# A change to a kernel

A Trainium2 kernel in raw Bass. Each change is traced through the code before it is run; then its result is given, and at the end why.

## The inputs

From the reference program:

~~~python
D_MODEL = 1024
BATCH = 1
SEQ = 2048
DEPTH = 1
CHUNK = 64
HEAD_DIM = 64
SB_WIDTH = D_MODEL // 2
N_SB_HEADS = SB_WIDTH // HEAD_DIM
POOL_WINDOWS = (2, 4, 8, 16)
N_POOL_GROUPS = len(POOL_WINDOWS)
POOL_WIDTH = D_MODEL // 2
POOL_GROUP_DIM = POOL_WIDTH // N_POOL_GROUPS
N_BRANCHES = 2
MIX_PROJ_WIDTH = 3 * SB_WIDTH + POOL_WIDTH + N_BRANCHES * D_MODEL
Q_BLOCK = 128
N_EXPERT_GROUPS = 4
EXPERTS_PER_GROUP = 8
N_EXPERTS = N_EXPERT_GROUPS * EXPERTS_PER_GROUP
TOP_K_INNER = 2
D_EXPERT = D_MODEL // 2
MOE_BLOCK = 256
N_MOD = 6
EPS = 1e-6
kernel_name = 'hybrid_stickbreak_pool_hmoe_block'
_drawn_inputs = setup_inputs
def setup_inputs(seed: int = 0) -> dict:
    key = jax.random.key(seed)
    ks = jax.random.split(key, 20)
    f32 = jnp.float32
    def nrm(k, shape, scale):
        return jax.random.normal(k, shape, f32) * scale
    L = DEPTH
    return {
        'x': nrm(ks[0], (BATCH, SEQ, D_MODEL), 1.0),
        'c': nrm(ks[1], (BATCH, D_MODEL), 1.0),
        'norm1_g': 1.0 + nrm(ks[2], (L, D_MODEL), 0.05),
        'norm2_g': 1.0 + nrm(ks[3], (L, D_MODEL), 0.05),
        'w_ada': nrm(ks[4], (L, D_MODEL, N_MOD * D_MODEL), 0.5 * D_MODEL ** -0.5),
        'b_ada': nrm(ks[5], (L, N_MOD * D_MODEL), 0.01),
        'w_in': nrm(ks[6], (L, D_MODEL, MIX_PROJ_WIDTH), D_MODEL ** -0.5),
        'pool_w': nrm(ks[7], (L, N_POOL_GROUPS, POOL_GROUP_DIM, POOL_GROUP_DIM), POOL_GROUP_DIM ** -0.5),
        'pool_scale': 1.0 + nrm(ks[8], (L, POOL_WIDTH), 0.1),
        'w_branch_sb': nrm(ks[9], (L, SB_WIDTH, D_MODEL), SB_WIDTH ** -0.5),
        'w_branch_pool': nrm(ks[10], (L, POOL_WIDTH, D_MODEL), POOL_WIDTH ** -0.5),
        'w_out': nrm(ks[11], (L, D_MODEL, D_MODEL), D_MODEL ** -0.5),
        'w_route_group': nrm(ks[12], (L, D_MODEL, N_EXPERT_GROUPS), D_MODEL ** -0.5),
        'b_route_group': nrm(ks[13], (L, N_EXPERT_GROUPS), 0.01),
        'w_route_expert': nrm(ks[14], (L, N_EXPERT_GROUPS, D_MODEL, EXPERTS_PER_GROUP), D_MODEL ** -0.5),
        'b_route_expert': nrm(ks[15], (L, N_EXPERT_GROUPS, EXPERTS_PER_GROUP), 0.01),
        'w_exp_gate': nrm(ks[16], (L, N_EXPERTS, D_MODEL, D_EXPERT), D_MODEL ** -0.5),
        'w_exp_up': nrm(ks[17], (L, N_EXPERTS, D_MODEL, D_EXPERT), D_MODEL ** -0.5),
        'w_exp_down': nrm(ks[18], (L, N_EXPERTS, D_EXPERT, D_MODEL), D_EXPERT ** -0.5),
        'norm_f_g': 1.0 + nrm(ks[19], (D_MODEL,), 0.05),
    }
def setup_inputs(seed=0):
    import zlib
    import numpy as np
    out = dict(_drawn_inputs(seed))
    spreads = {}
    factors = {'norm1_g': 4.256,
     'norm2_g': 3.151,
     'b_ada': 4.518,
     'pool_scale': 3.355,
     'b_route_group': 8.0,
     'b_route_expert': 8.0}
    for name, (base, spread) in spreads.items():
        noise = np.random.default_rng([zlib.crc32(name.encode()), seed]).standard_normal(out[name].shape)
        drawn = base * np.exp(spread * noise) if base else spread * noise
        out[name] = __import__('jax').numpy.asarray(drawn.astype(out[name].dtype))
    for name, factor in factors.items():
        out[name] = (out[name] * factor).astype(out[name].dtype)
    return out
~~~

## The kernel

This version passes the check below. Parts that the changes do not touch are left out, as marked.

~~~python
from contextlib import ExitStack
import concourse.bass as bass
from concourse import mybir
ALU = mybir.AluOpType
ACT = mybir.ActivationFunctionType
AX_X = mybir.AxisListType.X
F32 = mybir.dt.float32
I32 = mybir.dt.int32
U32 = mybir.dt.uint32
F32R = mybir.dt.float32r
ds = bass.ds
P = 128
SEQ, D = 2048, 1024
KD = D // P
TILES = SEQ // P
BANK = 512
HD = 64
SBW = D // 2
PAIRS = SBW // P
POOLW = D // 2
GROUPS = 4
WINDOWS = (2, 4, 8, 16)
PAD = 16
# ... lines 24 to 29 left out
K_OFF, V_OFF, P_OFF, GS_OFF, GP_OFF = SBW, 2 * SBW, 3 * SBW, 3 * SBW + POOLW, 3 * SBW + POOLW + D
class Scope:
# ... lines 32 to 34 left out
    def sb(self, name, shape, dt=F32):
        return self.stack.enter_context(self.nc.sbuf_tensor(f"{self.tag}_{name}", shape, dt))
    def ps(self, name, shape, dt=F32):
        return self.stack.enter_context(self.nc.psum_tensor(f"{self.tag}_{name}", shape, dt))
    def sem(self, name):
        handle = self.stack.enter_context(self.nc.semaphore(f"{self.tag}_{name}"))
        self.numbers.append(handle.num)
        return handle
    def sems(self, name, n):
        return [self.sem(f"{name}{k}") for k in range(n)]
def clear_phase(nc):
    numbers = sorted(Scope.numbers)
    first, end = numbers[0], numbers[-1] + 1
    assert numbers == list(range(first, end))
# ... lines 49 to 79 left out
def modulation_phase(nc, ins, const, mod1, c_act):
    N = 2 * D // BANK
    with ExitStack() as stack:
        s = Scope(nc, stack, "ada")
# ... lines 84 to 88 left out
        w_loaded = s.sems("w_loaded", N)
# ... lines 90 to 92 left out
        w_ada = ins["w_ada"][0].rearrange("(p k) n -> p k n", k=KD)
        block = stack.enter_context(nc.Block())
        @block.sync
        def _(sp):
            for n in range(N):
                sp.dma_start(w[:, n], w_ada[:, :, n * BANK:(n + 1) * BANK]).then_inc(w_loaded[n], 16)
            sp.dma_start(mod1[:], ins["b_ada"][0:1, 0:2 * D].partition_broadcast(P)).then_inc(b_loaded, 16)
# ... lines 100 to 114 left out
        def _(dve):
            dve.wait_ge(sig_done, 1)
            dve.tensor_tensor(c_act[:], c_col[:], c_sig[:], ALU.mult).then_inc(act_done, 1)
            dve.wait_ge(act_done, 1)
            for k in range(KD):
                dve.tensor_scalar(c_wide[:, k], const["ones"][:], c_act[:, k:k + 1], None, ALU.mult).then_inc(wide_done, 1)
            dve.wait_ge(b_loaded, 16)
            for n in range(N):
                dve.wait_ge(product_done, n + 1)
                part = mod1[:, n * BANK:(n + 1) * BANK]
                dve.tensor_tensor(part, part, out[:, n], ALU.add).then_inc(added, 1)
            dve.wait_ge(added, N)
            dve.wait_ge(g_loaded, 16)
            scale = mod1[:, D:2 * D]
            dve.scalar_tensor_tensor(scale, scale, 1.0, g[:], ALU.add, ALU.mult).then_inc(scaled, 1)
            dve.wait_ge(scaled, 1)
def front_phase(nc, ins, const, mod1, c_act, mod2, gate2, hT, opT_dram):
    CHUNKS, TC = SEQ // BANK, BANK // P
    RING = 3
    L = BANK + PAD
    with ExitStack() as stack:
        s = Scope(nc, stack, "fr")
        PARTS = ("high", "low")
# ... lines 138 to 144 stand in the diff
        pT = s.sb("pT", [P, 2, GROUPS, L])
        sums, mean, inv = s.sb("sums", [P, 2, L]), s.sb("mean", [P, 2, BANK]), s.sb("inv", [P, PAD])
# ... lines 147 to 153 stand in the diff
        piece_high, piece_low, piece_used = s.sem("piece_high"), s.sem("piece_low"), s.sem("piece_used")
        pT_done, filled, sums_done, mean_done = s.sem("pT_done"), s.sem("filled"), s.sem("sums_done"), s.sem("mean_done")
        map_done, opT_done = s.sem("map_done"), s.sem("opT_done")
# ... lines 157 to 165 stand in the diff
        w_ada = ins["w_ada"][0].rearrange("(p k) n -> p k n", k=KD)
# ... lines 167 to 173 stand in the diff
                        project(i - 1, q)
                    if i < CHUNKS and norm:
# ... lines 176 to 181 stand in the diff
                    project_end(i - 1)
                if 0 <= i - 2 < CHUNKS and pool_end:
                    pool_end(i - 2)
        def behind(work):
            return {"pool": lambda i, q: work(i, q - 2) if q >= 2 else None,
                    "pool_end": lambda i: [work(i, g) for g in (GROUPS - 2, GROUPS - 1)]}
        def tokens(i):
            c = CHUNKS - 1 - i
            return slice(c * BANK, (c + 1) * BANK)
        @block.sync
        def _(sp):
            def load_x(n):
                if n >= 2:
                    sp.wait_ge(scaled, n - 1)
# ... lines 196 to 227 stand in the diff
        def _(pe):
            def turn(n):
                pe.wait_ge(h_done, n + 1)
                if n:
                    pe.wait_ge(hT_done, n)
                for k in range(KD):
                    mm = pe.transpose(turned[:, k * P:(k + 1) * P], h[:, n % 2, k * P:(k + 1) * P], const["ident"][:])
                mm.then_inc(turn_done, 1)
            def project(i, q):
                if i == 0 and q == 0:
                    pe.wait_ge(w_low, GROUPS)
                if i and q == 0:
                    pe.wait_ge(pT_done, i * (GROUPS + 1) - 1)
                for k in (2 * q, 2 * q + 1):
                    n = i * KD + k
                    pe.wait_ge(piece_low, n + 1)
                    for g in range(GROUPS):
                        for a, b in ((0, 0), (0, 1), (1, 0)):
                            mm = pe.matmul(proj[:, g], w[a][:, g, k], piece[b][:, n % RING],
                                           start=(k == 0 and a + b == 0), stop=(k == KD - 1 and a == 1))
                    mm.then_inc(piece_used, 1)
            def pool(i, q):
                if q:
                    map_group(i, q - 1)
                if i == CHUNKS - 1:
                    for n in (2 * q, 2 * q + 1):
                        if n == 0:
                            pe.wait_ge(mac_dve, TILES * DVE_STEPS)
                            pe.wait_ge(mac_pool, TILES * POOL_STEPS)
# ... lines 257 to 261 left out
            def map_group(i, g):
                n = i * GROUPS + g
                if n == 0:
                    pe.wait_ge(small_loaded, 32)
# ... lines 266 to 269 left out
            schedule(norm=turn, project=project, pool=pool, pool_end=lambda i: map_group(i, GROUPS - 1))
        @block.scalar
        def _(act):
            def square(n):
                act.wait_ge(x_loaded[n % 2], 16 * (n // 2 + 1))
                if n >= 2:
                    act.wait_ge(rstd_done, n - 1)
                act.activation(junk[:], x[:, n % 2], ACT.Square, accum_out=ssq[:, n % 2:n % 2 + 1]).then_inc(ssq_done, 1)
                act.wait_ge(ssq_done, n + 1)
                act.activation(rms[:, n % 2:n % 2 + 1], ssq[:, n % 2:n % 2 + 1], ACT.Sqrt, bias=const["eps"][:],
                               scale=1.0 / D).then_inc(rms_done, 1)
            def norm(n):
# ... lines 282 to 289 stand in the diff
            def project(i, q):
                act.wait_ge(hT_done, (i + 1) * TC)
                for k in (2 * q, 2 * q + 1):
                    n = i * KD + k
                    if n >= RING:
                        act.wait_ge(piece_used, n - RING + 1)
                    act.copy(piece[0][:, n % RING], hT[:, k, tokens(i)]).then_inc(piece_high, 1)
            def take(i):
                act.wait_ge(piece_used, (i + 1) * KD)
                if i >= 2:
                    act.wait_ge(mean_done, (i - 1) * GROUPS)
                for g in range(GROUPS):
                    act.copy(pT[:, i % 2, g, 0:BANK], proj[:, g]).then_inc(pT_done, 1)
                if i:
                    act.wait_ge(pT_done, i * (GROUPS + 1) - 1)
                    act.copy(pT[:, i % 2, :, BANK:L], pT[:, 1 - i % 2, :, 0:PAD]).then_inc(pT_done, 1)
            def finish(i, g):
                n = i * GROUPS + g
                if n == 0:
                    act.wait_ge(small_loaded, 32)
                if n >= 2:
                    act.wait_ge(stored[n % 2], 16 * (n // 2))
# ... lines 312 to 314 left out
                act.dma_start(opT_dram[g * P:(g + 1) * P, tokens(i)], opT[:, n % 2]).then_inc(stored[n % 2], 16)
            def follow(i, q):
                if q >= 2:
                    finish(i, q - 2)
                if i == CHUNKS - 1:
                    for n in (2 * q, 2 * q + 1):
                        act.wait_ge(mod_summed, n + 1)
                        act.copy(rest(n * BANK, BANK), turned[:, (n % 2) * BANK:(n % 2 + 1) * BANK]).then_inc(mod_done, 1)
            square(0)
            schedule(norm=norm, project=project, project_end=take, project_first=True, pool=follow,
                     pool_end=behind(finish)["pool_end"])
            act.wait_ge(hT_done, TILES)
            for u in range(2):
                act.wait_ge(stored[u], 8 * CHUNKS * GROUPS)
        @block.gpsimd
        def _(pool):
            pool.memset(mod2[:], 0.0).then_inc(zeroed, 1)
            pool.memset(gate2[:], 0.0).then_inc(zeroed, 1)
            pool.memset(pT[:, 0, :, BANK:L], 0.0).then_inc(filled, 1)
            for j in range(PAD):
                pool.memset(inv[:, j:j + 1], 1.0 / (PAD - j)).then_inc(filled, 1)
            pool.wait_ge(bias_loaded, 32)
            steps = 0
            def add(out, a, b, op=ALU.add):
                nonlocal steps
                steps += 1
# ... lines 341 to 348 stand in the diff
                    half //= 2
                part = rest((2 * n + 1) * ADA, ADA)
                add(part, part, slot[:, 0])
        @block.vector
        def _(dve):
            done = 0
            def chained(ins_):
                nonlocal done
                done += 1
                ins_.then_inc(sums_done, 1)
                dve.wait_ge(sums_done, done)
            def low(out, source, high, sem):
                dve.tensor_tensor(out, source, high.bitcast(F32), ALU.subtract).then_inc(sem, 1)
            def norm(n):
                u = n % 2
                dve.wait_ge(rms_done, n + 1)
                dve.reciprocal(rstd[:, u:u + 1], rms[:, u:u + 1]).then_inc(rstd_done, 1)
                dve.wait_ge(rstd_done, n + 1)
                if n >= 2:
                    dve.wait_ge(turn_done, n - 1)
                dve.scalar_tensor_tensor(h[:, u], x[:, u], rstd[:, u:u + 1], scale, ALU.mult, ALU.mult).then_inc(scaled, 1)
# ... lines 370 to 389 stand in the diff
                    dve.wait_ge(piece_high, n + 1)
                    low(piece[1][:, n % RING], hT[:, k, tokens(i)], piece[0][:, n % RING], piece_low)
            def means(i, g):
                n = i * GROUPS + g
                width = WINDOWS[g]
                if n == 0:
                    dve.wait_ge(filled, 1 + PAD)
                if g == 0:
                    dve.wait_ge(pT_done, (i + 1) * (GROUPS + 1) - 1)
                if n:
                    dve.wait_ge(mean_done, n)
                p = pT[:, i % 2, g]
                src, length = p, L
                for level in range(g + 1):
                    out = sums[:, level % 2]
                    length -= 1 << level
                    chained(dve.tensor_tensor(out[:, 0:length], src[:, 0:length], src[:, 1 << level:length + (1 << level)], ALU.add))
                    src = out
                if n >= 2:
                    dve.wait_ge(map_done, n - 1)
                m = mean[:, n % 2]
                whole = BANK - (width - 1 if i == 0 else 0)
                op = dve.scalar_tensor_tensor(m[:, 0:whole], src[:, 0:whole], 1.0 / width, p[:, 0:whole], ALU.mult, ALU.subtract)
                if i == 0:
                    chained(op)
                    chained(dve.tensor_tensor(m[:, whole:BANK], src[:, whole:BANK], inv[:, PAD - (width - 1):PAD], ALU.mult))
# ... lines 416 to 424 stand in the diff
            dve.scalar_tensor_tensor(scale2, scale2, 1.0, g2, ALU.add, ALU.mult).then_inc(scale2_done, 1)
            dve.wait_ge(scale2_done, 1)
def attention_phase(nc, ins, const, hT, o_dram, w_loaded):
    CHUNK = BANK // P
    CHUNKS = SEQ // BANK
    RING = 3
    steps = []
    for q in range(TILES):
        for k in range(q, TILES, CHUNK):
            steps.append((q, k, min(CHUNK, TILES - k), k == q, k + CHUNK >= TILES))
    N = len(steps)
    PIECES = CHUNKS * KD
    last_step = {q: n for n, (q, _, _, _, last) in enumerate(steps) if last}
    PIECES_AT = (24, 27, 30)
    with ExitStack() as stack:
        s = Scope(nc, stack, "att")
        PARTS = ("high", "low")
        raw = s.sb("raw", [P, KD, P])
        w = [s.sb(f"w_{part}", [P, 3, KD, P], F32R) for part in PARTS]
        piece = [s.sb(f"piece_{part}", [P, RING, BANK], F32R) for part in PARTS]
# ... lines 445 to 458 left out
        w0_loaded, w_high, w_low, v_pad = s.sem("w0_loaded"), s.sem("w_high"), s.sem("w_low"), s.sem("v_pad")
# ... lines 460 to 464 left out
        o_done, o_stored = s.sem("o_done"), s.sems("o_stored", 2)
        w_in = ins["w_in"][0].rearrange("(k p) n -> p k n", p=P)
        block = stack.enter_context(nc.Block())
        def at(g, n, h):
# ... lines 469 to 473 left out
        def _(pool):
            with pool.Fori(1, PAIRS) as g:
                for j, off in enumerate((0, K_OFF, V_OFF)):
                    pool.wait_ge(w_low, g * 3 + j)
                    pool.dma_start(raw[:], w_in[:, :, ds(g * P + off, P)]).then_inc(w_loaded, 16)
# ... lines 479 to 481 left out
                    pool.tensor_copy(w[0][:, j], raw[:]).then_inc(w_high, 1)
                    pool.wait_ge(w_high, g * 3 + (j + 1))
                    pool.tensor_tensor(w[1][:, j], raw[:], w[0][:, j].bitcast(F32), ALU.subtract).then_inc(w_low, 1)
        @block.tensor
        def _(pe):
            pe.sem_inc(piece_used, RING)
            pe.wait_ge(v_pad, 1)
            with pe.Fori(0, PAIRS) as g:
                pe.wait_ge(w_low, g * 3 + 3)
                def turn_dv(c):
                    pe.wait_ge(dvT_done, g * CHUNKS + (c + 1))
                    if c >= 2:
                        pe.wait_ge(dv_done, g * CHUNKS + (c - 1))
# ... lines 495 to 497 left out
                for c in range(CHUNKS):
                    if c >= 2:
                        pe.wait_ge(high_done, g * (7 * CHUNKS) + 7 * (c - 1))
                        pe.wait_ge(low_done, g * (4 * CHUNKS) + 4 * (c - 1))
# ... lines 502 to 513 left out
                pe.wait_ge(high_done, g * (7 * CHUNKS) + 7 * (CHUNKS - 1))
                pe.wait_ge(low_done, g * (4 * CHUNKS) + 4 * (CHUNKS - 1))
                def scores(n):
                    q, k, m, _, _ = steps[n]
                    for h in range(2):
                        if n >= 2:
                            pe.wait_ge(stay_done, at(g, n - 2, h))
# ... lines 521 to 523 left out
                def turn(n):
                    m = steps[n][2]
                    for h in range(2):
                        pe.wait_ge(prod_done, at(g, n, h))
                        if n >= 1:
                            pe.wait_ge(prodT_done, at(g, n - 1, h))
# ... lines 530 to 533 left out
                def weigh(n):
                    q, k, m, first, last = steps[n]
                    for h in range(2):
                        if first and q:
                            pe.wait_ge(o_done, g * TILES + (q + 1))
                        pe.wait_ge(prodT_done, at(g, n, h))
# ... lines 540 to 547 left out
                pe.wait_ge(high_done, g * (7 * CHUNKS) + 7 * CHUNKS)
                pe.wait_ge(low_done, g * (4 * CHUNKS) + 4 * CHUNKS)
                turn_dv(CHUNKS - 2)
                turn_dv(CHUNKS - 1)
                pe.wait_ge(dv_done, g * CHUNKS + CHUNKS)
# ... lines 553 to 559 left out
        def projections(eng, g, split_piece, take):
# ... lines 561 to 564 left out
            take(g, CHUNKS - 1)
# ... lines 566 to 568 left out
        def _(act):
            def split_piece(g, n):
                act.wait_ge(piece_used, g * PIECES + (n + 1))
                act.copy(piece[0][:, n % RING], columns(n)).then_inc(piece_high, 1)
            def take(g, c):
# ... lines 574 to 576 left out
                for h in range(2):
                    act.copy(q_sides[h][side(h), tokens], q_bank[side(h)]).then_inc(high_done, 1)
                for h in range(2):
                    act.copy(k_twice[h][side(h), tokens], k_bank[side(h)]).then_inc(high_done, 1)
                for h in range(2):
                    act.copy(k_twice[h][side(h, other=True), tokens], k_bank[side(h)]).then_inc(high_done, 1)
                act.copy(vT[:, tokens], v_bank).then_inc(high_done, 1)
                if c >= 2:
                    copy_dv(g, c - 2)
            def copy_dv(g, c):
                act.wait_ge(dv_turned, g * CHUNKS + (c + 1))
                act.copy(dv[:, c * CHUNK:(c + 1) * CHUNK].rearrange("p t n -> p (t n)"), acc[:, c % 2]).then_inc(dv_done, 1)
            for j, off in enumerate((0, K_OFF, V_OFF)):
                if j:
                    act.wait_ge(w_low, j)
                act.dma_start(raw[:], w_in[:, :, off:off + P]).then_inc(w0_loaded, 16)
                act.wait_ge(w0_loaded, 16 * (j + 1))
                act.copy(w[0][:, j], raw[:]).then_inc(w_high, 1)
            for n in range(RING):
                split_piece(0, n)
            with act.Fori(0, PAIRS) as g:
                projections(act, g, split_piece, take)
                def stays(n):
                    m = steps[n][2]
                    for h in range(2):
                        act.wait_ge(z_done, at(g, n, h))
                        if n >= 2:
                            act.wait_ge(prod_done, at(g, n - 2, h))
# ... lines 605 to 607 left out
                copy_dv(g, CHUNKS - 2)
                copy_dv(g, CHUNKS - 1)
                for n in range(N):
# ... lines 611 to 616 left out
                    for h in range(2):
                        act.wait_ge(turn_done, at(g, n, h))
                        if n >= 2:
                            act.wait_ge(pv_done, at(g, n - 2, h))
                        act.copy(prodT[n % 2][h][:, 0:m * P], turned[:, h, 0:m * P]).then_inc(prodT_done, 1)
        @block.vector
        def _(dve):
            def low(out, source, high):
                return dve.tensor_tensor(out, source, high.bitcast(F32), ALU.subtract)
            def split_piece(g, n):
                dve.wait_ge(piece_high, g * PIECES + (n + 1))
                low(piece[1][:, n % RING], columns(n), piece[0][:, n % RING]).then_inc(piece_low, 1)
            def take(g, c):
                tokens = slice(c * BANK, (c + 1) * BANK)
                q_bank, k_bank, _ = banks[c % 2]
                dve.wait_ge(high_done, g * (7 * CHUNKS) + (7 * c + 2))
                for h in range(2):
                    low(q_sides[h][side(h, other=True), tokens], q_bank[side(h)], q_sides[h][side(h), tokens]).then_inc(low_done, 1)
                dve.wait_ge(high_done, g * (7 * CHUNKS) + (7 * c + 6))
                for h in range(2):
                    low(k_low[side(h), tokens], k_bank[side(h)], k_twice[h][side(h), tokens]).then_inc(low_done, 1)
                if c >= 1:
                    step_v(g, c - 1)
            def step_v(g, c):
                dve.wait_ge(high_done, g * (7 * CHUNKS) + 7 * min(c + 2, CHUNKS))
                if c >= 2:
                    dve.wait_ge(dv_turned, g * CHUNKS + (c - 1))
# ... lines 644 to 648 left out
            for j in range(3):
                dve.wait_ge(w_high, j + 1)
                low(w[1][:, j], raw[:], w[0][:, j]).then_inc(w_low, 1)
            for n in range(RING):
                split_piece(0, n)
            with dve.Fori(0, PAIRS) as g:
                projections(dve, g, split_piece, take)
                step_v(g, CHUNKS - 1)
                dve.wait_ge(dv_turned, g * CHUNKS + CHUNKS)
                def copy_o(q):
                    dve.wait_ge(pv_done, at(g, last_step[q], 1))
                    dve.wait_ge(o_stored[q % 2], g * (8 * TILES) + 16 * (q // 2 + 1))
                    dve.tensor_copy(o[:, q % 2].rearrange("p (h n) -> p h n", h=2), acc[:, :, 0:HD]).then_inc(o_done, 1)
                for n, (q, k, m, first, last) in enumerate(steps):
# ... lines 663 to 665 left out
                    for h in range(2):
                        dve.wait_ge(stay_done, at(g, n, h))
                        if n >= 2:
                            dve.wait_ge(turn_done, at(g, n - 2, h))
                        start = 1.0
                        if n >= 1:
                            dve.wait_ge(prod_done, at(g, n - 1, h))
# ... lines 673 to 675 left out
                        dve.tensor_tensor_scan(prod[:, h, n % 2, 0:m * P], stay[:, h, n % 2, 0:m * P], mask, start,
                                               ALU.mult, ALU.max).then_inc(prod_done, 1)
# ... lines 678 to 693 left out
def branches_phase(nc, ins, const, hT, o_dram, opT_dram, mT_dram):
    NB, TB, KS = SEQ // BANK, BANK // P, SBW // P
    UNITS = 2 * KD
    with ExitStack() as stack:
        s = Scope(nc, stack, "mix")
        PARTS = ("high", "low")
        raw_g, raw_b = s.sb("raw_g", [P, 2, KD, P]), s.sb("raw_b", [P, 2, KS, P])
        wg = [[s.sb(f"wg{j}_{part}", [P, KD, P], F32R) for part in PARTS] for j in range(2)]
        wb = [[s.sb(f"wb{j}_{part}", [P, KS, P], F32R) for part in PARTS] for j in range(2)]
        o, op = s.sb("o", [P, 2, SBW]), s.sb("op", [P, 2, BANK])
        hTb = [s.sb(f"hT_{part}", [P, KD, BANK], F32R) for part in PARTS]
        oT = [s.sb(f"oT_{part}", [P, KS, BANK], F32R) for part in PARTS]
        opT = [s.sb(f"opT_{part}", [P, KS, BANK], F32R) for part in PARTS]
        gate, part = s.sb("gate", [P, 2, BANK]), s.sb("part", [P, 2, BANK])
        mT = s.sb("mT", [P, BANK])
        gate_ps, branch_ps, turned = s.ps("gate_ps", [P, 2, BANK]), s.ps("branch_ps", [P, 2, BANK]), s.ps("turned", [P, 2, BANK])
        w_loaded, o_loaded, op_loaded, stored = s.sems("w_loaded", 2), s.sems("o_loaded", 2), s.sems("op_loaded", 2), s.sem("stored")
        w_high, wg_low, w_low = s.sem("w_high"), s.sem("wg_low"), s.sem("w_low")
# ... lines 712 to 715 left out
        w_in = ins["w_in"][0].rearrange("(k p) n -> p k n", p=P)
# ... lines 717 to 720 left out
        def _(sp):
            with sp.Fori(0, NB) as b:
                with sp.Fori(0, KD) as d:
                    for j, (off, wbr) in enumerate(((GS_OFF, w_sb), (GP_OFF, w_pl))):
                        sp.wait_ge(w_low, b * UNITS + 2 * d + (j + 1))
                        sp.dma_start(raw_g[:, j], w_in[:, :, ds(d * P + off, P)]).then_inc(w_loaded[j], 16)
# ... lines 727 to 737 left out
        def _(pe):
# ... lines 739 to 746 left out
            def unit(b, d, j, first, between=None):
                n = b * UNITS + 2 * d + j
                pe.wait_ge(w_low, n + 3)
# ... lines 750 to 801 left out
        def _(act):
            def split(n, j, i):
                act.wait_ge(w_loaded[j], i * 32 + 32)
                act.wait_ge(branch_mm, n + 1)
                act.copy(wg[j][0][:], raw_g[:, j]).then_inc(w_high, 1)
                act.copy(wb[j][0][:], raw_b[:, j]).then_inc(w_high, 1)
            def split_hT(b):
                act.wait_ge(gate_mm, b * UNITS + 1)
                for k in range(KD):
                    act.copy(hTb[0][:, k], columns(b, k)).then_inc(hT_high, 1)
            def start(b):
                act.wait_ge(branch_mm, b * UNITS + 2)
                for t in range(TB):
                    act.wait_ge(turn_done, b * TB + (t + 3))
                    act.copy(oT[0][:, :, t * P:(t + 1) * P], turned[:, t % 2].rearrange("p (k t) -> p k t", k=KS)).then_inc(oT_high, 1)
                for k in range(KS):
                    act.wait_ge(op_loaded[k % 2], b * (8 * KS) + 16 * (k // 2 + 1))
                    act.copy(opT[0][:, k], op[:, k % 2]).then_inc(opT_high, 1)
# ... lines 820 to 824 left out
            def finish(b, d):
                act.wait_ge(mT_done, b * KD + d + 2)
                act.dma_start(mT_dram[ds(d * P, P) if not isinstance(d, int) else slice(d * P, (d + 1) * P), ds(b * BANK, BANK)],
                              mT[:]).then_inc(stored, 16)
            act.sem_inc(stored, 16)
# ... lines 830 to 833 left out
            act.wait_ge(stored, 16 + 16 * KD * NB)
        @block.vector
        def _(dve):
            def low(out, source, high, done):
                dve.tensor_tensor(out, source, high.bitcast(F32), ALU.subtract).then_inc(done, 1)
            def split(n, j, i):
                dve.wait_ge(w_high, 2 * n + 1)
                dve.tensor_tensor(wg[j][1][:], raw_g[:, j], wg[j][0][:].bitcast(F32), ALU.subtract).then_inc(wg_low, 1)
                dve.wait_ge(w_high, 2 * n + 2)
                dve.wait_ge(wg_low, n + 1)
                dve.tensor_tensor(wb[j][1][:], raw_b[:, j], wb[j][0][:].bitcast(F32), ALU.subtract).then_inc(w_low, 1)
            def split_hT(b):
                for k in range(KD):
                    dve.wait_ge(hT_high, b * KD + (k + 1))
                    low(hTb[1][:, k], columns(b, k), hTb[0][:, k], hT_low)
            def start(b):
                for t in range(TB):
                    dve.wait_ge(oT_high, b * TB + (t + 1))
                    low(oT[1][:, :, t * P:(t + 1) * P], turned[:, t % 2].rearrange("p (k t) -> p k t", k=KS),
                        oT[0][:, :, t * P:(t + 1) * P], oT_low)
                for k in range(KS):
                    dve.wait_ge(opT_high, b * KS + (k + 1))
                    low(opT[1][:, k], op[:, k % 2], opT[0][:, k], opT_low)
            def unit(b, d, j):
# ... lines 858 to 861 left out
                dve.tensor_tensor(part[:, j], gate[:, j], branch_ps[:, j], ALU.mult).then_inc(part_done, 1)
                if j == 1:
                    dve.wait_ge(part_done, n + 3)
                    dve.wait_ge(stored, b * (16 * KD) + d * 16 + 16)
                    dve.tensor_tensor(mT[:], part[:, 0], part[:, 1], ALU.add).then_inc(mT_done, 1)
            dve.sem_inc(w_low, 2)
# ... lines 868 to 873 left out
def output_phase(nc, ins, const, mod2, logits, mT_dram, x2_dram, h2_dram):
    with ExitStack() as stack:
        s = Scope(nc, stack, "out")
        PARTS = ("high", "low")
        raw_w = s.sb("raw_w", [P, 2, D])
        w = [s.sb(f"w_{part}", [P, KD, D], F32R) for part in PARTS]
        raw_m = s.sb("raw_m", [P, 2, KD, P])
        mT = [[s.sb(f"mT{u}_{part}", [P, KD, P], F32R) for part in PARTS] for u in range(2)]
# ... lines 882 to 890 left out
        w_loaded, m_loaded, x_loaded, wr_loaded = s.sems("w_loaded", 2), s.sems("m_loaded", 2), s.sems("x_loaded", 2), s.sem("wr_loaded")
        w_high, w_low, m_high, m_low = s.sem("w_high"), s.sem("w_low"), s.sem("m_high"), s.sem("m_low")
        x2_stored, h_stored = s.sems("x2_stored", 2), s.sems("h_stored", 2)
# ... lines 894 to 897 left out
        gate1, shift, scale = mod2[:, 0:D], mod2[:, D:2 * D], mod2[:, 2 * D:3 * D]
# ... lines 899 to 902 left out
        def _(pool):
            def load(i, u):
                pool.wait_ge(m_low, 2 * i + (u + 1))
                pool.dma_start(raw_m[:, u], merged[:, :, ds(i * (2 * P) + u * P, P)]).then_inc(m_loaded[u], 16)
                pool.wait_ge(normed, 2 * i + (u + 1))
                pool.wait_ge(x2_stored[u], i * 16 + 16)
                pool.dma_start(x[:, u], ins["x"][0, ds(i * (2 * P) + u * P, P), :]).then_inc(x_loaded[u], 16)
            with pool.Fori(0, TILES // 2) as i:
                for u in range(2):
                    load(i, u)
        @block.sync
        def _(sp):
            for k in range(KD):
                if k >= 2:
                    sp.wait_ge(w_low, k - 1)
# ... lines 918 to 937 left out
        def _(pe):
            def project(i, u, first=False):
                pe.wait_ge(m_low, 2 * i + (u + 3))
                pe.wait_ge(gate_done, 2 * i + (u + 1))
                for k in range(KD):
                    if first:
                        pe.wait_ge(w_low, k + 1)
                    for a, b in ((0, 0), (0, 1), (1, 0)):
                        for c in range(D // BANK):
                            mm = pe.matmul(proj[:, u, c * BANK:(c + 1) * BANK], mT[u][a][:, k], w[b][:, k, c * BANK:(c + 1) * BANK],
                                           start=(k == 0 and a + b == 0), stop=(k == KD - 1 and a == 1))
                mm.then_inc(proj_done, 1)
# ... lines 950 to 963 left out
            project(0, 0, first=True)
            project(0, 1)
            turn(0, 0)
            pe.wait_ge(wr_loaded, 16 * (EG + 3))
            with pe.Fori(1, TILES // 2) as i:
                project(i, 0)
                turn(i - 1, 1)
                route(i - 1, 0)
                project(i, 1)
# ... lines 973 to 978 left out
        def _(act):
            def split(i, u):
                act.wait_ge(m_loaded[u], i * 16 + 16)
                act.wait_ge(proj_done, 2 * i + (u + 1))
                act.copy(mT[u][0][:], raw_m[:, u]).then_inc(m_high, 1)
# ... lines 984 to 989 left out
            def copy_hT(i, u):
                act.wait_ge(turn_done, 2 * i + (u + 3))
                act.wait_ge(route_done, 2 * i + (u + 1))
                act.copy(hT[u][:].rearrange("p k t -> p (k t)"), turned[:]).then_inc(hT_done, 1)
            act.sem_inc(hT_done, 1)
            split(0, 0)
            for k in range(KD):
                act.wait_ge(w_loaded[k % 2], 16 * (k // 2 + 1))
                act.copy(w[0][:, k], raw_w[:, k % 2]).then_inc(w_high, 1)
# ... lines 999 to 1018 left out
        def _(dve):
            def low(out, source, high, done):
                dve.tensor_tensor(out, source, high.bitcast(F32), ALU.subtract).then_inc(done, 1)
            def split(i, u):
                dve.wait_ge(m_high, 2 * i + (u + 1))
                low(mT[u][1][:], raw_m[:, u], mT[u][0][:], m_low)
            def add(i, u):
                dve.wait_ge(proj_done, 2 * i + (u + 3))
                dve.wait_ge(x2_done, 2 * i + (u + 1))
                dve.tensor_tensor(scaled_out[:], proj[:, u], gate1, ALU.mult).then_inc(gate_done, 1)
                dve.wait_ge(gate_done, 2 * i + (u + 3))
                dve.wait_ge(x_loaded[u], i * 16 + 16)
                dve.tensor_tensor(x[:, u], x[:, u], scaled_out[:], ALU.add).then_inc(x2_done, 1)
            def normalise(i, u):
# ... lines 1033 to 1037 left out
                dve.scalar_tensor_tensor(h[:, u], x[:, u], rstd[:, u:u + 1], scale, ALU.mult, ALU.mult).then_inc(normed, 1)
                dve.wait_ge(normed, 2 * i + (u + 3))
                dve.tensor_tensor(h[:, u], h[:, u], shift, ALU.add).then_inc(h_done, 1)
            def take(i, u):
                dve.wait_ge(route_done, 2 * i + (u + 3))
                dve.tensor_tensor(logits[:, ds(2 * i + u, 1), :].rearrange("p a n -> p (a n)"), routed[:, u, 0:EG + NE],
                                  bias[:], ALU.add).then_inc(logits_done, 1)
# ... lines 1045 to 1050 left out
            for k in range(KD):
                dve.wait_ge(w_high, k + 1)
                low(w[1][:, k], raw_w[:, k % 2], w[0][:, k], w_low)
            split(0, 1)
            dve.wait_ge(wr_loaded, 16 * (EG + 3))
            add(0, 0)
            normalise(0, 0)
            split(1, 0)
            add(0, 1)
            normalise(0, 1)
            split(1, 1)
            with dve.Fori(1, TILES // 2 - 1) as i:
                add(i, 0)
# ... lines 1064 to 1066 left out
                add(i, 1)
# ... lines 1068 to 1071 left out
            add(i, 0)
            normalise(i, 0)
            take(i - 1, 0)
            add(i, 1)
# ... lines 1076 to 1080 left out
def dispatch_phase(nc, const, logits, weight, slot, tables):
    T = TILES
    with ExitStack() as stack:
# ... lines 1084 to 1106 left out
        at = {}
        count = [0]
        block = stack.enter_context(nc.Block())
        @block.vector
        def _(dve):
            def step(ins_, name=None):
                count[0] += 1
                ins_.then_inc(done, 1)
                dve.wait_ge(done, count[0])
                if name:
                    at[name] = count[0]
            def first_best(values, top, n, hot_out):
# ... lines 1119 to 1121 left out
                step(dve.scalar_tensor_tensor(hot_out, places, -float(n), tmp, ALU.add, ALU.mult))
                step(dve.tensor_reduce(index[:], hot_out, AX_X, ALU.min))
                step(dve.tensor_scalar(index[:], index[:], float(n), None, ALU.add))
# ... lines 1125 to 1129 left out
            step(dve.tensor_reduce(gsum[:], tmp4[:], AX_X, ALU.add))
            step(dve.reciprocal(p_group[:], gsum[:]))
            first_best(gl, gmax[:], EG, g_hot[:])
            step(dve.tensor_tensor(inner[:], el[:, :, 0], g_hot[:, :, 0:1].to_broadcast([P, T, EPG]), ALU.mult))
            for g in range(1, EG):
                step(dve.tensor_tensor(tmp8[:], el[:, :, g], g_hot[:, :, g:g + 1].to_broadcast([P, T, EPG]), ALU.mult))
# ... lines 1136 to 1196 left out
        def _(act):
            act.wait_ge(done, at["group_gap"])
            act.activation(tmp4[:], tmp4[:], ACT.Exp).then_inc(exp_done, 1)
            act.wait_ge(done, at["best_gap"])
            act.activation(gap[:], gap[:], ACT.Sigmoid).then_inc(weight_done, 1)
        @block.tensor
        def _(pe):
            pe.wait_ge(done, at["counted"])
# ... lines 1205 to 1207 left out
            for j in range(2):
                pe.wait_ge(done, at[f"hot{j}"])
# ... lines 1210 to 1213 left out
def experts_phase(nc, ins, const, gate2, tables, h2_dram, y_dram):
    ZERO_COLS = 256
    HALF = KD * F // 2
    PIECES = 6
    GATE, UP, DOWN = (0, 1), (2, 3), (4, 5)
    ON_POOL = (3, 5)
    with ExitStack() as stack:
        s = Scope(nc, stack, "moe")
        raw = s.sb("raw", [P, PIECES, HALF])
        high, low = s.sb("high", [P, PIECES, HALF], F32R), s.sb("low", [P, PIECES, HALF], F32R)
# ... lines 1224 to 1235 left out
        h_loaded, stored = s.sems("h_loaded", 2), s.sems("stored", 2)
        raw_loaded, high_done, low_done = s.sems("raw_loaded", PIECES), s.sems("high_done", PIECES), s.sems("low_done", PIECES)
# ... lines 1238 to 1263 left out
        def _(sp):
            def load(n, pieces):
                with sp.If(is_new(sp, n)):
                    e = sp.value_load(tables["expert"][0:1, ds(n, 1)], min_val=0, max_val=NE - 1)
                    o = ordinal(sp, n)
                    for c in pieces:
                        sp.wait_ge(low_done[c], o)
                        sp.dma_start(raw[:, c], source[c][ds(e, 1), :, (c % 2) * HALF:(c % 2 + 1) * HALF].rearrange(
                            "e p n -> (e p) n")).then_inc(raw_loaded[c], 16)
# ... lines 1273 to 1286 left out
        def split_low(eng, c, o):
            eng.wait_ge(high_done[c], o)
            eng.tensor_tensor(low[:, c], raw[:, c], high[:, c].bitcast(F32), ALU.subtract).then_inc(low_done[c], 1)
# ... lines 1290 to 1317 left out
        def _(pe):
            def product(out, x, pieces, cols):
                k_half = HALF // cols
                for c in range(cols // BANK):
                    for k in range(2 * k_half):
                        at = (k % k_half) * cols + c * BANK
                        w_high = high[:, pieces[k // k_half], at:at + BANK]
                        w_low = low[:, pieces[k // k_half], at:at + BANK]
# ... lines 1326 to 1485 left out
def final_phase(nc, ins, const, weight, slot, x2_dram, y_dram, out):
    with ExitStack() as stack:
        s = Scope(nc, stack, "fin")
        B = 3
# ... lines 1490 to 1494 left out
        x_loaded, y_loaded, g_loaded, stored = s.sems("x_loaded", B), s.sems("y_loaded", B), s.sem("g_loaded"), s.sems("stored", B)
# ... lines 1496 to 1556 left out
def hybrid_layer_kernel(nc, ins, out):
# ... lines 1558 to 1564 left out
    with ExitStack() as stack:
# ... lines 1566 to 1568 left out
            "before": s.sb("before", [P, P]), "ones": s.sb("ones", [P, P]), "causal": s.sb("causal", [P, BANK]),
            "eps": s.sb("eps", [P, 1]), "iota": s.sb("iota", [P, P]), "rows": s.sb("rows", [P, TILES], U32),
        }
        gate2 = s.sb("gate2", [P, D])
        w_loaded = s.sem("w_loaded")
        Scope.numbers = []
        c_act = s.sb("c_act", [P, KD])
        logits = s.sb("logits", [P, TILES, EG + NE])
        weight, slot = s.sb("weight", [P, 2, TILES]), s.sb("slot", [P, 2, TILES], U32)
        constants_phase(nc, const)
        with nc.sbuf_tensor("mod2", [P, 3 * D], F32) as mod2:
            with nc.sbuf_tensor("hT", [P, KD, SEQ], F32) as hT:
                with nc.sbuf_tensor("mod1", [P, 2 * D], F32) as mod1:
# ... lines 1582 to 1596 left out
def kernel(**inputs):
# ... lines 1598 to 1601 left out
    arrays, ins = {}, {}
    for name in _INS:
# ... lines 1604 to 1608 left out
        ins[name] = nc.dram_tensor(f"in_{name}", a.shape, mybir.dt.from_np(a.dtype), kind="ExternalInput").ap()
# ... lines 1610 to 1613 left out
~~~

## The check

Each version is built for the chip and then run in the instruction-level simulator with its race detector on. The run must end, and the outputs must be finite and agree with the reference within bounds. A version can fail by a data race, a semaphore race, a deadlock, NaN or inf, wrong values, a read of memory that it has not written, or a refusal by the build. The simulator fills memory that was never written with NaN and refuses most reads of bytes that still belong to an earlier tile.

## Change 1, to the kernel above

~~~diff
--- before.py
+++ after.py
@@ -138,7 +138,7 @@
         x, h = s.sb("x", [P, 2, D]), s.sb("h", [P, 2, D])
         junk = s.sb("junk", [P, D])
         ssq, rms, rstd = s.sb("ssq", [P, 2]), s.sb("rms", [P, 2]), s.sb("rstd", [P, 2])
-        raw = s.sb("raw", [P, 2, KD, P])
+        raw = s.sb("raw", [P, GROUPS, KD, P])
         w = [s.sb(f"w_{part}", [P, GROUPS, KD, P], F32R) for part in PARTS]
         w2, p_scale = s.sb("w2", [P, GROUPS, P]), s.sb("p_scale", [P, GROUPS])
         piece = [s.sb(f"piece_{part}", [P, RING, BANK], F32R) for part in PARTS]
@@ -147,7 +147,7 @@
         opT = s.sb("opT", [P, 2, BANK])
         turned = s.ps("turned", [P, KD * P])
         proj, mapped = s.ps("proj", [P, GROUPS, BANK]), s.ps("mapped", [P, 2, BANK])
-        x_loaded, raw_loaded, small_loaded, stored = s.sems("x_loaded", 2), s.sems("raw_loaded", 2), s.sem("small_loaded"), s.sems("stored", 2)
+        x_loaded, raw_loaded, small_loaded, stored = s.sems("x_loaded", 2), s.sems("raw_loaded", GROUPS), s.sem("small_loaded"), s.sems("stored", 2)
         ssq_done, rms_done, rstd_done, scaled, h_done = (s.sem("ssq_done"), s.sem("rms_done"), s.sem("rstd_done"),
                                                          s.sem("scaled"), s.sem("h_done"))
         turn_done, hT_done, w_high, w_low = s.sem("turn_done"), s.sem("hT_done"), s.sem("w_high"), s.sem("w_low")
@@ -157,9 +157,10 @@
         shift, scale = mod1[:, 0:D], mod1[:, D:2 * D]
         w_in = ins["w_in"][0].rearrange("(k p) n -> p k n", p=P)
         ADA = 2 * D // TILES
-        ada = s.sb("ada", [P, 2, KD, ADA])
+        assert ADA == P
+        ada = raw
         g2 = x[:, 0]
-        ada_loaded, g2_loaded, bias_loaded, zeroed = s.sems("ada_loaded", 2), s.sem("g2_loaded"), s.sem("bias_loaded"), s.sem("zeroed")
+        ada_loaded, g2_loaded, bias_loaded, zeroed = s.sems("ada_loaded", 4), s.sem("g2_loaded"), s.sem("bias_loaded"), s.sem("zeroed")
         DVE_STEPS, POOL_STEPS = KD, 5
         mac_dve, mac_pool = s.sem("mac_dve"), s.sem("mac_pool")
         mod_summed, mod_done, scale2_done = s.sem("mod_summed"), s.sem("mod_done"), s.sem("scale2_done")
@@ -167,7 +168,8 @@
         block = stack.enter_context(nc.Block())
         def rest(at, n):
             return mod2[:, at:at + n] if at < 3 * D else gate2[:, at - 3 * D:at - 3 * D + n]
-        def schedule(norm=None, project=None, pool=None, project_end=None, pool_end=None, project_first=False):
+        def schedule(norm=None, project=None, pool=None, project_end=None, pool_end=None,
+                     project_first=False, sums=None):
             for i in range(CHUNKS + 2):
                 for q in range(TC):
                     if project_first and 0 <= i - 1 < CHUNKS:
@@ -176,6 +178,8 @@
                         norm(i * TC + q)
                     if not project_first and 0 <= i - 1 < CHUNKS and project:
                         project(i - 1, q)
+                    if 0 <= i - 1 < CHUNKS and sums:
+                        sums((i - 1) * TC + q)
                     if 0 <= i - 2 < CHUNKS and pool:
                         pool(i - 2, q)
                 if 0 <= i - 1 < CHUNKS and project_end:
@@ -196,32 +200,32 @@
                 t = TILES - 1 - n
                 sp.dma_start(x[:, n % 2], ins["x"][0, t * P:(t + 1) * P, :]).then_inc(x_loaded[n % 2], 16)
                 if n < GROUPS:
-                    if n >= 2:
-                        sp.wait_ge(w_low, n - 1)
-                    sp.dma_start(raw[:, n % 2], w_in[:, :, P_OFF + n * P:P_OFF + (n + 1) * P]).then_inc(raw_loaded[n % 2], 16)
+                    sp.dma_start(raw[:, n], w_in[:, :, P_OFF + n * P:P_OFF + (n + 1) * P]).then_inc(raw_loaded[n], 16)
                 if n == GROUPS:
                     sp.dma_start(w2[:], ins["pool_w"][0].rearrange("g c n -> c g n")).then_inc(small_loaded, 16)
                     sp.dma_start(p_scale[:], ins["pool_scale"][0].rearrange("(g p) -> p g", p=P),
                                  allow_slow_non_contiguous=True).then_inc(small_loaded, 16)
-            def load_ada(n):
+            def load_ada(j):
+                if j == 0:
+                    sp.wait_ge(w_low, GROUPS)
                 for u, (summed, count) in enumerate(((mac_dve, DVE_STEPS), (mac_pool, POOL_STEPS))):
-                    if n:
-                        sp.wait_ge(summed, n * count)
-                    at = 2 * D + (2 * n + u) * ADA
-                    sp.dma_start(ada[:, u], w_ada[:, :, at:at + ADA]).then_inc(ada_loaded[u], 16)
-                if n == 0:
-                    sp.wait_ge(zeroed, 2)
-                    sp.dma_start(mod2[0:1], ins["b_ada"][0:1, 2 * D:5 * D]).then_inc(bias_loaded, 16)
-                    sp.dma_start(gate2[0:1], ins["b_ada"][0:1, 5 * D:]).then_inc(bias_loaded, 16)
+                    if j >= 2:
+                        sp.wait_ge(summed, (j - 1) * count)
+                    at, slot = 2 * D + (2 * j + u) * ADA, 2 * (j % 2) + u
+                    sp.dma_start(ada[:, slot], w_ada[:, :, at:at + ADA]).then_inc(ada_loaded[slot], 16)
             load_x(0)
             load_x(1)
-            load_ada(0)
-            def load(n):
-                if n + 2 < TILES:
-                    load_x(n + 2)
-                if n + 1 < TILES:
-                    load_ada(n + 1)
-            schedule(norm=load)
+            sp.wait_ge(zeroed, 2)
+            sp.dma_start(mod2[0:1], ins["b_ada"][0:1, 2 * D:5 * D]).then_inc(bias_loaded, 16)
+            sp.dma_start(gate2[0:1], ins["b_ada"][0:1, 5 * D:]).then_inc(bias_loaded, 16)
+            def project(i, q):
+                j = i * TC + q
+                if j == 0:
+                    load_ada(0)
+                    load_ada(1)
+                if j + 2 < TILES:
+                    load_ada(j + 2)
+            schedule(norm=lambda n: load_x(n + 2) if n + 2 < TILES else None, project=project)
             sp.wait_ge(scaled, TILES)
             sp.dma_start(g2, ins["norm2_g"][0:1].partition_broadcast(P)).then_inc(g2_loaded, 16)
         @block.tensor
@@ -282,8 +286,8 @@
                 if n + 1 < TILES:
                     square(n + 1)
                 if n < GROUPS:
-                    act.wait_ge(raw_loaded[n % 2], 16 * (n // 2 + 1))
-                    act.copy(w[0][:, n], raw[:, n % 2]).then_inc(w_high, 1)
+                    act.wait_ge(raw_loaded[n], 16)
+                    act.copy(w[0][:, n], raw[:, n]).then_inc(w_high, 1)
                 t = TILES - 1 - n
                 act.wait_ge(turn_done, n + 1)
                 act.copy(hT[:, :, t * P:(t + 1) * P], turned[:].rearrange("p (k t) -> p k t", k=KD)).then_inc(hT_done, 1)
@@ -341,8 +345,8 @@
                 pool.tensor_tensor(out, a, b, op).then_inc(mac_pool, 1)
                 pool.wait_ge(mac_pool, steps)
             for n in range(TILES):
-                pool.wait_ge(ada_loaded[1], 16 * (n + 1))
-                slot, half = ada[:, 1], KD // 2
+                pool.wait_ge(ada_loaded[2 * (n % 2) + 1], 16 * (n // 2 + 1))
+                slot, half = ada[:, 2 * (n % 2) + 1], KD // 2
                 add(slot, slot, c_act[:].unsqueeze(2).to_broadcast([P, KD, ADA]), ALU.mult)
                 while half:
                     add(slot[:, 0:half], slot[:, 0:half], slot[:, half:2 * half])
@@ -370,20 +374,21 @@
                 dve.wait_ge(scaled, n + 1)
                 dve.tensor_tensor(h[:, u], h[:, u], shift, ALU.add).then_inc(h_done, 1)
             def sum_rows(n):
-                dve.wait_ge(ada_loaded[0], 16 * (n + 1))
+                slot = 2 * (n % 2)
+                if n == 0:
+                    dve.wait_ge(bias_loaded, 32)
+                dve.wait_ge(ada_loaded[slot], 16 * (n // 2 + 1))
                 part = rest(2 * n * ADA, ADA)
                 for k in range(KD):
                     if k:
                         dve.wait_ge(mac_dve, KD * n + k)
-                    dve.scalar_tensor_tensor(part, ada[:, 0, k], c_act[:, k:k + 1], part, ALU.mult, ALU.add).then_inc(mac_dve, 1)
+                    dve.scalar_tensor_tensor(part, ada[:, slot, k], c_act[:, k:k + 1], part, ALU.mult, ALU.add).then_inc(mac_dve, 1)
             def norm_ahead(n):
                 if n + 1 < TILES:
                     norm(n + 1)
-                if n:
-                    sum_rows(n - 1)
                 if n < GROUPS:
                     dve.wait_ge(w_high, n + 1)
-                    low(w[1][:, n], raw[:, n % 2], w[0][:, n], w_low)
+                    low(w[1][:, n], raw[:, n], w[0][:, n], w_low)
             def project(i, q):
                 for k in (2 * q, 2 * q + 1):
                     n = i * KD + k
@@ -416,9 +421,7 @@
                     op = dve.tensor_tensor(m[:, whole:BANK], m[:, whole:BANK], p[:, whole:BANK], ALU.subtract)
                 op.then_inc(mean_done, 1)
             norm(0)
-            dve.wait_ge(bias_loaded, 32)
-            schedule(norm=norm_ahead, project=project, pool=lambda i, q: (means(i, q), sum_rows(TILES - 1) if (i, q) == (CHUNKS - 2, 0) else None),
-                     project_first=True)
+            schedule(norm=norm_ahead, project=project, pool=means, sums=sum_rows, project_first=True)
             dve.wait_ge(g2_loaded, 16)
             dve.wait_ge(mod_done, 3 * D // BANK)
             scale2 = mod2[:, 2 * D:3 * D]
~~~

### Trace

1. Hunks in order.
 - `raw` grows from [P,2,KD,P] to [P,GROUPS,KD,P].
 - `raw_loaded` becomes 4 semaphores.
 - The `ada` tensor goes and becomes an alias of `raw`, with `assert ADA == P`. `ada_loaded` becomes 4 semaphores.
 - `schedule` gains `sums`, called after norm/project and before pool.
 - SP: the raw loads lose their `w_low` wait. `load_ada` uses 4 slots and starts after `w_low` reaches 4. The bias loads move out of `load_ada` to right after `load_x(1)`, still before the schedule. Ada loads run from `project`.
 - ACT: reads `raw[:, n]` and waits on `raw_loaded[n]`.
 - Pool: its slot becomes `2*(n%2)+1`.
 - DVE: `sum_rows` uses slot `2*(n%2)` and carries the bias wait. It moves out of `norm_ahead` and the pool lambda into `sums`.

2. Shapes and space. ADA = 2*1024/16 = 128 = P, so the assert holds. `raw` goes from 8 KiB to 16 KiB per partition. The removed `ada` was 2*8*128*4 = 8 KiB, so the net change is zero. Four more semaphores join 35 in this scope. `clear_phase` asserts a contiguous range of numbers. The new handles come through the same `s.sem`, so they extend the range like any other. Both tensors are F32, so the alias reinterprets nothing.

3. Raw slots without the `w_low` wait. Previously raw(2) reused slot 0. Now `sp.dma_start(raw[:, n], ...)` for n = 0..3 writes each slot once, and each has its own semaphore reaching 16. ACT waits `raw_loaded[n], 16` and copies. DVE waits `w_high, n + 1` before reading `raw[:, n]`. No earlier reader of a slot exists in this phase, so the removed wait guarded nothing that remains.

4. Can an ada DMA overwrite raw weights still being read? `load_ada(0)` begins with `sp.wait_ge(w_low, GROUPS)`. The fourth `w_low` comes from `low` for n = 3, which itself waited `w_high` 4. DVE and ACT are strict FIFO, and both increments sit on the reading instructions. So w_low = 4 covers all four ACT reads and all four DVE reads, and the chain through `raw_loaded` covers the raw DMAs. The j = 1 loads into slots 2 and 3 follow that same wait in SP program order.

5. Slot reuse by hand.
 - j=0: slots 0 and 1. j=1: slots 2 and 3.
 - j=2: slot 0 after `mac_dve >= 8`, slot 1 after `mac_pool >= 5`.
 - j=3: slot 2 after 16, slot 3 after 10.
 - j=15: slots 2 and 3 after 14*8 = 112 and 70, the ends of sum 13, their previous user.

 `sum_rows(0)` gives 8 increments, each k waiting on the one before. Pool gives a multiply, halves 4, 2 and 1, then the final add: 5 steps, each waited. So the thresholds cover every read and every in-place write of the slot.

6. Could two DMAs in flight share an `ada_loaded` semaphore, letting a partial count satisfy a wait? For slot 0, DMA j=2 is issued only after mac_dve 8, which follows DVE's `wait_ge(ada_loaded[0], 16)`. The wait for n = 2 is 16*(1+1) = 32. For n = 15, slot 2 waits for 128, the eighth load. One load per semaphore is outstanding, so no count is ambiguous. Pool has the same arithmetic on slots 1 and 3.

7. Bias and zeroing. Pool's two `zeroed` memsets come first on its queue. SP waits `zeroed, 2`, issues both bias DMAs, and Pool waits 32 before its adds. DVE's old wait before the schedule is gone. Does DVE touch `mod2` or `gate2` earlier now? `norm` uses `mod1` through `scale` and `shift`, while `low`, `project` and `means` use others. The first touch is `part = rest(0, 128)` in `sum_rows(0)`, after `if n == 0: dve.wait_ge(bias_loaded, 32)`. Later sums follow on the same queue.

8. Start-up progress. SP issues load_x(0), load_x(1) and the bias, then norm n=0..3 gives load_x(2)..(5), with `scaled` waits 1..4. DVE's `norm(0)` then `norm_ahead(0..3)` produce scaled 5 and w_low 4. Raw(3) goes out at SP norm n=1, and ACT's norm(3) copies it. PE turn and ACT copies in chunk 0 need no ada load. Nothing here depends on SP having reached `project`.

9. Step j = 0 (i=1, q=0). SP: load_x(6) waits scaled 5, reached in `norm_ahead(3)`; then loads 0 and 1, then load_ada(2), which blocks on mac_dve 8. DVE: project(0,0), norm(5), then sums(0). norm(5) needs x(5), issued at SP norm 3, and turn_done 4. project(0,0) needs piece_high 1 and 2, which ACT gives after hT_done 4. ACT does project first and then norm(4) with square(5), so it is not stuck. DVE reaches sums(0), its data is already issued, and mac_dve 8 frees SP.

10. Middle step j. SP issues load_x(j+6), then load_ada(j+2), which waits for sum j. DVE at step j needs x(j+5) and load j, both issued by SP at earlier steps: x(j+5) at step j-1, ada j at step j-2. load_x(j+6) waits scaled j+5, produced by norm(j+4) at DVE step j-1. Every edge points to an earlier step, so no cycle forms. Pool needs only its own slot loads, so `mac_pool` also advances.

11. Last steps. `sums` covers (i-1)*4+q for i = 1..4, so n = 0..15 exactly once. SP issues up to load_ada(15) at j = 13, since `j + 2 < TILES`. At i=4 norm is off while sums 12..15 still run. PE at i=5 waits for 128 on mac_dve and 80 on mac_pool, both the final totals. Does DVE need anything from PE's i=5 work before sums(15)? DVE at i=4 runs project(3), sums, and means(2). `means` waits on `map_done` for earlier groups and `pT_done` of chunk 2, neither behind PE's mac wait. ACT's `take(3)` waits mean_done 8, given at DVE i=3. The end is reachable.

12. Values. Columns loaded are `2*D + (2*j+u)*ADA`, and DVE and Pool parts are `2n*ADA` and `(2n+1)*ADA`: the same mapping as before. The Pool products use `slot` of [P,8,128] and reduce over k as before. DVE operands `ada[:, slot, k]` and `part` are [P,128] in SBUF starting at partition 0, so the quadrant rule for two SBUF inputs is met. `means` as the pool callback does the same work without the tuple.

13. x and g2. `g2 = x[:, 0]` is still loaded after `scaled, TILES`. The `scaled` waits of load_x are unchanged, so x(n) still lands after norm(n-2).

14. Weighing. No fault was found. The riskiest new access is the first ada DMA into `raw`, which held weights being split; `sp.wait_ge(w_low, GROUPS)` closes it, and the `(j - 1) * count` waits close later reuse. The forecast is a pass, with the residual risk in the left-out lines.

Verdict before the run: it passes the check (chance of passing: 92 in 100).

### Result

The version passed the check.

## Why change 1 passed

A near version deadlocked:

~~~text
DeadlockException: Deadlock detected!
simulate(): machine quiescent with 6 timeline(s) still parked — deadlock:
  Core 0: DVE waits for SP, SP waits for DVE.
  The program has branches, so an instruction said to be still to come may never run.
  Core 0: DVE is stuck at I-1457 (EventSemaphore, just before kernel.py:369): fr_bias_loaded (Sem150) is 0 and must be >= 32. SP I-199 (DMACopy, kernel.py:211) would add 16, but comes 7 instructions after I-188, where SP is stuck; 1 more instruction would add to it.
[cut]
~~~

From that version to this one:

~~~diff
--- before.py
+++ after.py
@@ -208,7 +208,4 @@
             def load_ada(j):
                 if j == 0:
-                    sp.wait_ge(zeroed, 2)
-                    sp.dma_start(mod2[0:1], ins["b_ada"][0:1, 2 * D:5 * D]).then_inc(bias_loaded, 16)
-                    sp.dma_start(gate2[0:1], ins["b_ada"][0:1, 5 * D:]).then_inc(bias_loaded, 16)
                     sp.wait_ge(w_low, GROUPS)
                 for u, (summed, count) in enumerate(((mac_dve, DVE_STEPS), (mac_pool, POOL_STEPS))):
@@ -219,4 +216,7 @@
             load_x(0)
             load_x(1)
+            sp.wait_ge(zeroed, 2)
+            sp.dma_start(mod2[0:1], ins["b_ada"][0:1, 2 * D:5 * D]).then_inc(bias_loaded, 16)
+            sp.dma_start(gate2[0:1], ins["b_ada"][0:1, 5 * D:]).then_inc(bias_loaded, 16)
             def project(i, q):
                 j = i * TC + q
@@ -376,4 +376,6 @@
             def sum_rows(n):
                 slot = 2 * (n % 2)
+                if n == 0:
+                    dve.wait_ge(bias_loaded, 32)
                 dve.wait_ge(ada_loaded[slot], 16 * (n // 2 + 1))
                 part = rest(2 * n * ADA, ADA)
@@ -420,5 +422,4 @@
                 op.then_inc(mean_done, 1)
             norm(0)
-            dve.wait_ge(bias_loaded, 32)
             schedule(norm=norm_ahead, project=project, pool=means, sums=sum_rows, project_first=True)
             dve.wait_ge(g2_loaded, 16)
~~~

The move of the ada loads into SP's `project` could most easily have broken start-up. SP reaches `load_ada(0)` only after `load_x(2)` to `load_x(6)`, which wait for `scaled` 1 to 5. DVE raises `scaled` once per `norm`.

In the near version `load_ada(0)` also issued the two bias DMAs, while DVE ran `dve.wait_ge(bias_loaded, 32)` straight after `norm(0)`. `scaled` therefore stayed at 1. SP could pass `load_x(2)`, but `load_x(3)` needs 2. The message matches: DVE waits for `fr_bias_loaded` at 0, and the SP DMA that would add 16 comes after I-188, where SP is stuck. That I-188 is held by the `scaled` 2 wait is likely; the cut text does not name it.

The passing version issues both bias DMAs after `load_x(1)`, behind only `sp.wait_ge(zeroed, 2)`, which Pool's first two memsets meet. It also moves DVE's wait to `if n == 0` in `sum_rows`, its first use of the bias rows. By the code either move alone would break the cycle; neither was run alone. The rule comes from the code: each queue runs in order, so a wait must not precede work that the awaited DMA's own queue needs before it reaches that DMA.

The reuse of `raw` is kept right by `sp.wait_ge(w_low, GROUPS)`, then by `(j - 1) * count`.

On a chip. No chip run of this version is shown, and a pass in the simulator leaves that open.

The trace in hindsight. The forecast was right. Steps 7 and 8 decided it: the bias DMAs come before SP's schedule, and DVE produces `scaled` 5 and `w_low` 4 without any ada load.

Step 10 is false where it says "Every edge points to an earlier step". `load_ada(j+2)` waits for `mac_dve` (j+1)*8, the end of sum j, which DVE runs in the same step j. At j = 0, sum 0 also needs ada load 0, issued in that same step. No cycle forms, because SP issues the data for sum j before the wait on it, as step 9 traced for j = 0.

The result settles start-up and the last trips for this run. Step 14 named the `raw` reuse as the riskiest access and passed over the placement of the bias wait. No step rested on a guess.

To carry over. When a DMA is moved later on its issuing queue, list the waits ahead of its new place and check that no engine blocks on that DMA before making the increments those waits need.
